# A change to a kernel

A Trainium2 kernel in raw Bass. Each change is traced through the code before it is run; then its result is given, and at the end why.

## The inputs

From the reference program:

~~~python
D_MODEL = 1024
BATCH = 1
SEQ = 2048
DEPTH = 1
HEAD_DIM = 64
MIX_WIDTH = D_MODEL
A_WIDTH = MIX_WIDTH // 4
A_HEADS = A_WIDTH // HEAD_DIM
CHUNK = 128
B_WIDTH = MIX_WIDTH // 2
B_HEADS = B_WIDTH // HEAD_DIM
B_KV_HEADS = B_HEADS // 4
KV_WIDTH = B_KV_HEADS * HEAD_DIM
WINDOW = 128
BLOCK = WINDOW
N_BUCKETS = 32
MAX_DISTANCE = 128
C_WIDTH = MIX_WIDTH - A_WIDTH - B_WIDTH
CONV_WIDTH = 31
IN_WIDTH = 2 * A_WIDTH + B_WIDTH + 2 * KV_WIDTH + 2 * C_WIDTH
N_EXPERTS = 32
N_GROUPS = 4
EXPERTS_PER_GROUP = N_EXPERTS // N_GROUPS
TOP_K = 2
D_EXPERT = D_MODEL // 2
MOE_BLOCK = 128
ALPHA = (2 * DEPTH) ** 0.25
BETA = (8 * DEPTH) ** -0.25
LN_EPS = 1e-5
ADA_SCALE = 0.2
NEG_INF = -1e30
kernel_name = 'hybrid_gmlp_swa_conformer_grouped_moe_encoder'
_drawn_inputs = setup_inputs
def setup_inputs(seed: int = 0) -> dict:
    key = jax.random.key(seed)
    ks = iter(jax.random.split(key, 40))
    def nrm(shape, s=1.0):
        return s * jax.random.normal(next(ks), shape, jnp.float32)
    L = DEPTH
    return {
        'x': nrm((BATCH, SEQ, D_MODEL)),
        'c': nrm((BATCH, D_MODEL)),
        'ada_w': nrm((L, D_MODEL, 6 * D_MODEL), ADA_SCALE * D_MODEL ** -0.5),
        'ada_b': nrm((L, 6 * D_MODEL), 0.02),
        'w_in': nrm((L, D_MODEL, IN_WIDTH), D_MODEL ** -0.5),
        'b_in': nrm((L, IN_WIDTH), 0.02),
        'gmlp_ln_g': 1.0 + nrm((L, A_WIDTH), 0.02),
        'gmlp_ln_b': nrm((L, A_WIDTH), 0.02),
        'gmlp_ws': nrm((L, A_HEADS, CHUNK, CHUNK), CHUNK ** -0.5),
        'gmlp_bs': 1.0 + nrm((L, A_HEADS, CHUNK), 0.02),
        'attn_sink': nrm((L, B_HEADS), 0.5),
        'conv_w': nrm((L, CONV_WIDTH, C_WIDTH), CONV_WIDTH ** -0.5),
        'conv_b': nrm((L, C_WIDTH), 0.02),
        'conv_ln_g': 1.0 + nrm((L, C_WIDTH), 0.02),
        'conv_ln_b': nrm((L, C_WIDTH), 0.02),
        'w_out': nrm((L, MIX_WIDTH, D_MODEL), BETA * MIX_WIDTH ** -0.5),
        'b_out': nrm((L, D_MODEL), 0.02),
        'ln_mix_g': 1.0 + nrm((L, D_MODEL), 0.02),
        'ln_mix_b': nrm((L, D_MODEL), 0.02),
        'w_gate': nrm((L, N_EXPERTS, D_MODEL, D_EXPERT), D_MODEL ** -0.5),
        'w_up': nrm((L, N_EXPERTS, D_MODEL, D_EXPERT), D_MODEL ** -0.5),
        'w_down': nrm((L, N_EXPERTS, D_EXPERT, D_MODEL), BETA * D_EXPERT ** -0.5),
        'ln_ffn_g': 1.0 + nrm((L, D_MODEL), 0.02),
        'ln_ffn_b': nrm((L, D_MODEL), 0.02),
        'rel_bias': nrm((N_BUCKETS, B_HEADS), 0.5),
        'router_w': nrm((D_MODEL, N_EXPERTS), D_MODEL ** -0.5),
        'router_bias': nrm((N_EXPERTS,), 0.01),
    }
def setup_inputs(seed=0):
    import zlib
    import numpy as np
    out = dict(_drawn_inputs(seed))
    spreads = {}
    factors = {'gmlp_ln_g': 3.631,
     'gmlp_ln_b': 4.599,
     'gmlp_bs': 3.406,
     'attn_sink': 8.0,
     'conv_ln_g': 3.731,
     'conv_ln_b': 6.593,
     'ln_ffn_g': 2.827,
     'ln_ffn_b': 2.91}
    for name, (base, spread) in spreads.items():
        noise = np.random.default_rng([zlib.crc32(name.encode()), seed]).standard_normal(out[name].shape)
        drawn = base * np.exp(spread * noise) if base else spread * noise
        out[name] = __import__('jax').numpy.asarray(drawn.astype(out[name].dtype))
    for name, factor in factors.items():
        out[name] = (out[name] * factor).astype(out[name].dtype)
    return out
~~~

## The kernel

This version passes the check below. Parts that the changes do not touch are left out, as marked.

~~~python
import math
from contextlib import ExitStack
import numpy as np
import concourse.bass as bass
from concourse import mybir
ALU = mybir.AluOpType
ACT = mybir.ActivationFunctionType
AX = mybir.AxisListType
F32 = mybir.dt.float32
F32R = mybir.dt.float32r
I32 = mybir.dt.int32
P = 128
# ... lines 13 to 15 left out
DC = D // P
# ... lines 17 to 19 left out
C_W, TAPS = 256, 31
HALO = TAPS // 2
CC = C_W // P
# ... lines 23 to 36 left out
HALF = 512
# ... lines 38 to 44 left out
WORD, N_ALL = range(TABLE_ROWS)
WORD_MAX = 16 * E - 1
# ... lines 47 to 133 left out
GATE, VALUE, SGU_V, SGU_U, KEY, VAL, QUERY = range(7)
CHUNK_KINDS = ((GATE, VALUE), (GATE, VALUE), (SGU_V, SGU_V), (SGU_U, SGU_U), (KEY, VAL), (QUERY, QUERY),
               (QUERY, QUERY))
CHUNK_PAIRS = len(CHUNK_KINDS)
CHUNKS = 2 * CHUNK_PAIRS
PER_HALF = 4 * CHUNK_PAIRS
UNITS = 2 * PER_HALF
MACROS = SEQ // HALF
QPAIRS = B_HEADS // 2
EDGE = 32
SPAN = SEQ // 2
CONV_FIRST = (0, SPAN - EDGE // 2)
CONV_COUNT = (SPAN - EDGE // 2, SPAN + EDGE // 2)
LN_WINDOWS = (((0, 512), (512, 496)), ((0, 352), (352, 344), (696, 344)))
# ... lines 148 to 155 stand in the diff
ADA_AHEAD = 2
WO_AT = 17
WO_ROWS = DC + 1
def unit_of(n):
    h, r = divmod(n, PER_HALF)
    return h, r // 4, r % 4 // 2, r % 2
def kind_of(n):
    _, p, _, side = unit_of(n)
    return CHUNK_KINDS[p][side]
def filled_by(n):
# ... lines 166 to 174 left out
def project_tokens(nc, io, keep):
    with ExitStack() as ctx:
        def sb(name, shape, dt=F32):
            return ctx.enter_context(nc.sbuf_tensor(name, shape, dt))
        def sem(name):
            keep["done_semaphores"].append(nc.alloc_semaphore(name=name))
# ... lines 181 to 185 left out
        x_raw = keep["x_raw"]
# ... lines 187 to 191 left out
        sig = sb("sig", [P, 2, HALF])
        y_win = sb("y_win", [P, CC, EDGE + SPAN + EDGE // 2])
        conv = sb("conv", [P, CC, SPAN + EDGE // 2])
# ... lines 195 to 198 left out
        cat_stage = sb("cat_stage", [P, 2, 2, HALF])
# ... lines 200 to 207 left out
        mod = sb("mod", [P, 2 * DC])
        mod_rows = sb("mod_rows", [P, 2, HALF])
        b_in = sb("b_in_cols", [P, CHUNKS])
        g_ws = sb("g_ws", [P, A_HEADS, P])
        g_bs = sb("g_bs_rows", [P, A_HEADS, P])
        g_gain = sb("g_gain", [P, 2])
        g_shift = sb("g_shift", [P, A_W])
        g_bias = sb("g_bias", [P, 2, P])
        cw = sb("cw", [P, CC, TAPS + 3])
        relb = sb("relb", [N_BUCKETS + 1, B_HEADS])
        onehot = v_nat[0:N_BUCKETS + 1, 0:2, :].rearrange("p a b -> p (a b)")
# ... lines 219 to 224 stand in the diff
                    conv[:, :, :].rearrange("p a b -> p (a b)")[:, 0:2 * D]]
        wo_stage = [x[:, :, :].rearrange("p a b -> p (a b)") for x in (gelu_v, v_nat)]
        wo_stage_hi = gelu_u[:, :, :].rearrange("p a b -> p (a b)")
        gain1 = tmp[:, :, :].rearrange("p a b -> p (a b)")
        ada_late = [x_raw[:, 4 * i:4 * i + 4, :].rearrange("p a b -> p (a b)") for i in range(2)]
        banks = [ctx.enter_context(nc.psum_tensor(f"proj_bank{b}", [P, HALF], F32)) for b in range(8)]
        V_BANKS, MIX_BANKS, VAL_BANK, ADA_BANK = (3, 4), (5, 6), 3, 7
        consts_landed, params_landed = sem("consts_landed"), sem("params_landed")
        ada_landed = [sem(f"ada_landed_{i}") for i in range(ADA_RING)]
        ada_used, ada_copied, ada_summed, mod_ready = (
# ... lines 235 to 246 left out
        x_landed = [sem(f"x_landed_{i}") for i in range(4)]
        x_mod_act, x_mod_dve, x_high, x_low = sem("x_mod_act"), sem("x_mod_dve"), sem("x_high"), sem("x_low")
        w_landed = [sem(f"w_landed_{i}") for i in range(2)]
        w_high, w_low = sem("w_high"), sem("w_low")
        filled, act_emptied, dve_emptied, kq_high = (
            sem("proj_filled"), sem("act_emptied"), sem("dve_emptied"), sem("kq_high"))
# ... lines 253 to 256 left out
        val_filled, val_emptied = sem("val_filled"), sem("val_emptied")
        conv_steps, dve_steps = sem("conv_steps"), sem("dve_steps")
        mean_filled, cen_ready, sq_ready, var_filled, std_ready, norm_ready, silu_ready = (
            sem("mean_filled"), sem("cen_ready"), sem("sq_ready"), sem("var_filled"), sem("std_ready"),
            sem("norm_ready"), sem("yc_silu_ready"))
        cat_high, cat_low = sem("cat_high"), sem("cat_low")
        cat_stored = [sem(f"cat_stored_{i}") for i in range(2)]
        q_bias_ready = sem("q_bias_ready")
        late_cat = [cat_stage[:, 0], cat_stage[:, 1], gelu_v, gelu_u, tmp, sig]
        late_cat_high, late_cat_low, yc_stored = sem("late_cat_high"), sem("late_cat_low"), sem("yc_stored")
# ... lines 267 to 273 stand in the diff
            h, m = divmod(macro, 2)
            return h * (4 + 2 * len(LN_WINDOWS[0])) + 2 * m + c
        def yc_index(h, w, c):
            return ya_index(2 * h + 1, 1) + 1 + 2 * w + c
        N_STAGED = ya_index(3, 1) + 1
        def chunk_of(h, p, side):
            return CHUNKS * h + 2 * p + side
        def next_pair(h, p):
            return (h, p + 1) if p + 1 < CHUNK_PAIRS else (h + 1, 0)
        def y_source(h, c, tap):
            first = EDGE + CONV_FIRST[h] - SPAN * h - HALO + tap
            return y_win[:, c, first:first + CONV_COUNT[h]]
        def conv_cols(h, w):
            a, n = LN_WINDOWS[h][w]
# ... lines 288 to 290 left out
        def _(sp):
# ... lines 292 to 300 left out
            def load_pair(k):
                if k >= 4:
                    sp.wait_ge(x_low, x_at(1, k - 4))
                for macro in range(2):
                    sp.dma_start(raw_x(macro, k), io["xT"][macro, :, HALF * k:HALF * (k + 1)]
                                 ).then_inc(x_landed[k % 4], 16)
            def load_w(h, p, side):
                c = chunk_of(h, p, side)
                if c >= 2:
                    sp.wait_ge(w_low, c - 1)
# ... lines 311 to 317 stand in the diff
                if i < 2:
                    sp.wait_ge(x_low, x_at(0, 4 * i + 3))
                else:
                    sp.wait_ge(late_used, i - 1)
                sp.dma_start(ada_late[i % 2], io["ada_w"][DC + i]).then_inc(late_landed[i % 2], 16)
            def store_cat(index, dst):
                sp.wait_ge(cat_low, index + 1)
                for hl in range(2):
                    sp.dma_start(dst(hl), cat_stage[:, index % 2, hl, 0:dst(hl).shape[-1]] if len(dst(hl).shape) == 2
                                 else cat_stage[:, index % 2, hl, :].rearrange("p (t c) -> p t c", c=P)
                                 ).then_inc(cat_stored[index % 2], 16)
            def store_ya(macro):
                for c in range(2):
                    store_cat(ya_index(macro, c), lambda hl: io["ya"][4 * macro:4 * macro + 4, :, c, hl, :].rearrange(
                        "t p n -> p t n"))
            def store_yc(h, w):
                a, n = LN_WINDOWS[h][w]
                a += CONV_FIRST[h]
                for c in range(CC):
                    store_cat(yc_index(h, w, c), lambda hl: io["yc"][:, c, hl, a:a + n])
            def store_late_yc(w):
                a, n = LN_WINDOWS[1][w]
                a += CONV_FIRST[1]
                for c in range(CC):
                    sp.wait_ge(late_cat_low, CC * w + c + 1)
                    sp.dma_start(io["yc"][:, c, :, a:a + n], late_cat[CC * w + c][:, :, 0:n]).then_inc(yc_stored, 16)
# ... lines 344 to 367 left out
            for n in range(UNITS):
                h, p, m, side = unit_of(n)
                r = n % PER_HALF
# ... lines 371 to 380 left out
                if h == 0 and r in (13, 21):
                    part = 0 if r == 13 else 1
                    sp.wait_ge(rows_ready, part + 1)
                    sp.dma_start(io["mods"][2 * part:2 * part + 2, :].rearrange("a (b n) -> (a b) n", n=HALF),
                                 mod_rows[0:P:32, part, :]).then_inc(rows_stored, 16)
                if h == 0 and r == 20:
                    sp.wait_ge(toe_stored, 16)
                    sp.dma_start(io["toe"].ap(), io["toe_row"].unsqueeze(1).to_broadcast([B_HEADS, P, 4 * P])
                                 ).then_inc(toe_spread, 16)
                if h == 0 and r == 19:
# ... lines 391 to 403 stand in the diff
                    sp.dma_start(keep["x_raw"][:, 0:B_HEADS * BAND // HALF, :].rearrange("p a b -> p (a b)").rearrange(
                        "p (h n) -> p h n", h=B_HEADS),
                        bass.AP(io["toe"], 0, [[4 * P - 1, P], [4 * P * P, B_HEADS], [1, BAND]])
                        ).then_inc(keep["band_landed"], 16)
                    for t in range(2):
                        for slot in range(2):
                            sp.wait_ge(q_stored[slot], 16 * units_up_to(PER_HALF - 1, (QUERY,)))
                        sp.dma_start(keep["q_tile"][:, t].rearrange("p a b c -> p (a b c)").bitcast(F32),
                                     io["q"][t].rearrange("p a b c -> p (a b c)")).then_inc(keep["q_landed"][t], 16)
            store_late_yc(0)
# ... lines 414 to 416 left out
            for slot in range(2):
                sp.wait_ge(cat_stored[slot], 16 * N_STAGED)
                sp.wait_ge(q_stored[slot], 16 * units_up_to(UNITS - 1, (QUERY,)))
# ... lines 420 to 422 left out
        def _(pe):
# ... lines 424 to 440 left out
            def project_first(k):
                for n in (0, 1, 2, 3) if k < DC - 1 else FIRST:
# ... lines 443 to 446 left out
                    if side == 0:
                        pe.wait_ge(x_low, x_at(m, k))
# ... lines 449 to 471 left out
            def project(n):
# ... lines 473 to 480 left out
                for k in range(DC):
                    if p == 0 and side == 0:
                        pe.wait_ge(x_low, DC * macro + k + 1)
# ... lines 484 to 496 left out
            def transpose_sgu(macro):
                pe.wait_ge(act_emptied, units_up_to(PER_HALF * (macro // 2) + 9 + 2 * (macro % 2), EMPTIED_BY_ACT))
# ... lines 499 to 524 left out
            def transpose_val(macro):
                pe.wait_ge(act_emptied, units_up_to(PER_HALF * (macro // 2) + 17 + 2 * (macro % 2), EMPTIED_BY_ACT))
# ... lines 527 to 532 left out
            def conv_mean(h):
                pe.wait_ge(conv_steps, CC * TAPS * (h + 1))
# ... lines 535 to 540 left out
                for w in range(len(LN_WINDOWS[h])):
                    n = LN_WINDOWS[h][w][1]
                    for c in range(CC):
                        last = mm(banks[LN_BANKS[w]][:, 0:n], C["mean_c"], conv[:, c, conv_cols(h, w)],
                                  start=(c == 0), stop=(c == CC - 1))
                    last.then_inc(mean_filled, 1)
            def conv_var(h):
                for w in range(len(LN_WINDOWS[h])):
                    n = LN_WINDOWS[h][w][1]
                    pe.wait_ge(sq_ready, windows_before(h, w) + 1)
                    for c in range(CC):
                        last = mm(banks[LN_BANKS[w]][:, 0:n], C["mean_c"], y_win[:, c, conv_cols(h, w)],
                                  start=(c == 0), stop=(c == CC - 1))
                    last.then_inc(var_filled, 1)
            for n in range(len(FIRST), UNITS):
                project(n)
                h, r = divmod(n, PER_HALF)
# ... lines 558 to 577 left out
        def _(dve):
# ... lines 579 to 596 left out
            def finish_mod(k):
                dve.wait_ge(ada_summed, k + 1)
                stt(mod[:, :].rearrange("p (s k) -> p s k", s=2)[:, :, k], banks[MOD_BANKS[k % 2]][:, 0:2], C_W / 32,
# ... lines 600 to 608 left out
            def modulate_next(k):
                dve.wait_ge(x_landed[k % 4], 32 * (k // 4 + 1))
                dve.wait_ge(mod_ready, k + 1)
                ts(raw_x(1, k), raw_x(1, k), mod[:, DC + k:DC + k + 1], mod[:, k:k + 1], ALU.mult, ALU.add
                   ).then_inc(x_mod_dve, 1)
            def split_x(macro, k):
                dve.wait_ge(x_high, x_at(macro, k))
                low(x_lo[macro % 2][:, k, :], raw_x(macro, k), x_hi[macro % 2][:, k, :].bitcast(F32)
                    ).then_inc(x_low, 1)
# ... lines 618 to 628 left out
                if k + 1 < DC:
                    finish_mod(k + 1)
            dve.wait_ge(ada_used, DC)
            nc.vector.memset(y_win[:, :, 0:EDGE], 0.0).then_inc(dve_steps, steps.one())
            nc.vector.memset(y_win[:, :, EDGE + SPAN:], 0.0).then_inc(dve_steps, steps.one())
            def convolve(h):
                for c in range(CC):
                    for tap in range(TAPS):
                        done = CC * TAPS * h + TAPS * c + tap
                        out = conv[:, c, 0:CONV_COUNT[h]]
# ... lines 639 to 644 stand in the diff
                        else:
                            dve.wait_ge(conv_steps, done)
                            stt(out, y_source(h, c, tap), cw[:, c, tap:tap + 1], out, ALU.mult, ALU.add
                                ).then_inc(conv_steps, 1)
                        yield tap
            def normalise_sgu(macro):
                dve.wait_ge(vT_filled, macro + 1)
                for i in range(4):
                    bank = banks[V_BANKS[i // 2]]
                    last = nc.vector.bn_stats(v_stat[:, i, :], bank[:, (i % 2) * A_W:(i % 2 + 1) * A_W])
# ... lines 655 to 674 left out
            def gate_sgu(macro):
                dve.wait_ge(mix_filled, macro + 1)
                dve.wait_ge(act_emptied, units_up_to(PER_HALF * (macro // 2) + 13 + 2 * (macro % 2), EMPTIED_BY_ACT))
# ... lines 678 to 684 left out
                    tt(gelu_u[:, c, :], tmp[:, c, :], gelu_u[:, c, :], ALU.mult).then_inc(ya_ready, 1)
                for c in range(2):
                    index = ya_index(macro, c)
                    dve.wait_ge(cat_high, index + 1)
                    low(cat_stage[:, index % 2, 1, :].bitcast(F32R), gelu_u[:, c, :], cat_stage[:, index % 2, 0, :]
                        ).then_inc(cat_low, 1)
            def centre(h):
                for w in range(len(LN_WINDOWS[h])):
                    n, at = LN_WINDOWS[h][w][1], windows_before(h, w)
                    dve.wait_ge(mean_filled, at + 1)
# ... lines 695 to 702 stand in the diff
                    nc.vector.reciprocal(std[:, cols], std[:, cols]).then_inc(dve_steps, steps.one())
                    after()
                    tt(conv[:, :, cols], conv[:, :, cols], std[:, cols].unsqueeze(1).to_broadcast([P, CC, n]),
                       ALU.mult).then_inc(norm_ready, 1)
            def split_late_yc(w):
                n = LN_WINDOWS[1][w][1]
                for c in range(CC):
                    dve.wait_ge(late_cat_high, CC * w + c + 1)
# ... lines 711 to 718 stand in the diff
                        dve.wait_ge(cat_high, index + 1)
                        low(cat_stage[:, index % 2, 1, 0:n].bitcast(F32R), conv[:, c, conv_cols(h, w)],
                            cat_stage[:, index % 2, 0, 0:n]).then_inc(cat_low, 1)
            for h in range(2):
                taps = convolve(h)
                for r in range(PER_HALF):
                    n = PER_HALF * h + r
                    _, p, m, side = unit_of(n)
                    macro, kind, bank = 2 * h + m, kind_of(n), banks[bank_of(n)]
                    if n == UNITS - 1:
# ... lines 729 to 731 left out
                    bias = b_in[:, chunk:chunk + 1]
                    if kind == VALUE:
                        if h == 1 and p == 0 and m == 0:
                            dve.wait_ge(var_filled, len(LN_WINDOWS[0]))
# ... lines 736 to 740 left out
                        stt(y_win[:, p, at:at + HALF], bank[:, :], bias, sig[:, m, :], ALU.add, ALU.mult
                            ).then_inc(dve_emptied, 1)
                    elif kind == KEY:
                        dve.wait_ge(kq_high, units_up_to(n, (KEY, QUERY)))
                        cols = slice(HALF * macro, HALF * (macro + 1))
                        stt(k_all[:, 1, cols], bank[:, :], bias, k_all[:, 0, cols].bitcast(F32), ALU.add,
                            ALU.subtract).then_inc(dve_emptied, 1)
                    elif kind == QUERY:
                        dve.wait_ge(kq_high, units_up_to(n, (KEY, QUERY)))
                        dve.wait_ge(q_bias_ready, 1)
                        slot = (units_up_to(n, (QUERY,)) - 1) % 2
                        stt(q_stage[:, slot, 1, :].bitcast(F32R), bank[:, :], bias, q_stage[:, slot, 0, :], ALU.add,
# ... lines 753 to 785 left out
                        normalise_sgu(2 * h)
                        next(taps)
                        finish_sgu(2 * h)
                    if r == 12:
                        normalise_sgu(2 * h + 1)
                        next(taps)
                        finish_sgu(2 * h + 1)
                    if r == 13:
                        gate_sgu(2 * h)
                    if r == 15:
# ... lines 796 to 807 stand in the diff
        @block.scalar
        def _(act):
            af = nc.scalar.activation
            act.dma_start(b_in[:, :], io["b_in"]).then_inc(consts_landed, 16)
            act.wait_ge(consts_landed, 16 * N_CONSTS)
            af(ada_sig[:, :], ada_c[:, :], ACT.Sigmoid).then_inc(ada_sig_ready, 1)
            act.wait_ge(toe_filled, 1)
            nc.scalar.mul(toe, banks[4][0:B_HEADS, :], -1.0).then_inc(toe_ready, 1)
            def split_w(h, p, side):
                c = chunk_of(h, p, side)
                act.wait_ge(w_landed[side], 16 * (c // 2 + 1))
                if c >= 2:
                    act.wait_ge(filled, filled_by(PER_HALF * (c - 2 >= CHUNKS) + 4 * ((c - 2) % CHUNKS // 2) + 2 + side))
                if CHUNK_KINDS[p][side] == QUERY:
                    nc.scalar.mul(w_hi[side][:, :, :], w_raw[side][:, :, :], MINUS_SCALE).then_inc(w_high, 1)
                else:
# ... lines 824 to 830 stand in the diff
            split_w(0, 0, 0)
            split_w(0, 0, 1)
            for k in range(DC):
                act.wait_ge(mod_ready, k + 1)
                act.wait_ge(x_landed[k % 4], 32 * (k // 4 + 1))
                af(x_raw[:, k, :], x_raw[:, k, :], ACT.Identity, bias=mod[:, k:k + 1],
                   scale=mod[:, DC + k:DC + k + 1]).then_inc(x_mod_act, 1)
                act.wait_ge(x_mod_act, k + 1)
                split_x(0, k)
                act.wait_ge(x_mod_dve, k + 1)
# ... lines 841 to 847 left out
            def high_ya(macro):
                for c in range(2):
                    index = ya_index(macro, c)
                    act.wait_ge(ya_ready, 2 * macro + c + 1)
                    if index >= 2:
                        act.wait_ge(cat_stored[index % 2], 32 * (index // 2))
                    nc.scalar.copy(cat_stage[:, index % 2, 0, :].bitcast(F32R), gelu_u[:, c, :]).then_inc(cat_high, 1)
            def square(h):
                for w in range(len(LN_WINDOWS[h])):
                    act.wait_ge(cen_ready, windows_before(h, w) + 1)
                    af(y_win[:, :, conv_cols(h, w)], conv[:, :, conv_cols(h, w)], ACT.Square).then_inc(sq_ready, 1)
            def root(h):
                for w in range(len(LN_WINDOWS[h])):
# ... lines 861 to 868 stand in the diff
                    for c in range(CC):
                        last = af(conv[:, c, cols], conv[:, c, cols], ACT.Silu, bias=cw[:, c, TAPS + 2:TAPS + 3],
                                  scale=cw[:, c, TAPS + 1:TAPS + 2])
                    last.then_inc(silu_ready, 1)
                    act.wait_ge(silu_ready, at + 1)
                    for c in range(CC):
                        index = yc_index(h, w, c)
                        act.wait_ge(cat_stored[index % 2], 32 * (index // 2))
                        nc.scalar.copy(cat_stage[:, index % 2, 0, 0:n].bitcast(F32R), conv[:, c, cols]
                                       ).then_inc(cat_high, 1)
            def late_silu(w):
                cols, n, at = conv_cols(1, w), LN_WINDOWS[1][w][1], windows_before(1, w)
                act.wait_ge(norm_ready, at + 1)
                for c in range(CC):
                    last = af(conv[:, c, cols], conv[:, c, cols], ACT.Silu, bias=cw[:, c, TAPS + 2:TAPS + 3],
                              scale=cw[:, c, TAPS + 1:TAPS + 2])
                last.then_inc(silu_ready, 1)
                if w == 0:
                    for slot in range(2):
                        act.wait_ge(cat_stored[slot], 16 * N_STAGED)
                else:
                    act.wait_ge(vT_filled, MACROS)
                    act.wait_ge(cat_low, N_STAGED)
                    act.wait_ge(dve_emptied, units_up_to(PER_HALF + 7, EMPTIED_BY_DVE))
                act.wait_ge(silu_ready, at + 1)
                for c in range(CC):
                    nc.scalar.copy(late_cat[CC * w + c][:, 0, 0:n].bitcast(F32R), conv[:, c, cols]
                                   ).then_inc(late_cat_high, 1)
            for n in range(UNITS):
                h, p, m, side = unit_of(n)
                r = n % PER_HALF
                if n == UNITS - 2:
                    late_silu(0)
                if n == UNITS - 1:
                    late_silu(1)
                    late_silu(2)
# ... lines 905 to 910 stand in the diff
                    af(sig[:, m, :], bank[:, :], ACT.Sigmoid, bias=bias).then_inc(act_emptied, 1)
                elif kind == SGU_V:
                    if macro > 0:
                        act.wait_ge(vT_filled, macro)
                    if macro == 2:
                        act.wait_ge(wo_hi_stored, 16 * WO_ROWS)
                        act.wait_ge(wo_lo_stored[0], 16 * (WO_ROWS - WO_ROWS // 2))
                    act.wait_ge(filled, filled_by(n))
                    af(gelu_v[:, side, :], bank[:, :], ACT.Gelu_apprx_tanh, bias=bias).then_inc(act_emptied, 1)
                elif kind == SGU_U:
                    if macro > 0:
                        act.wait_ge(cat_low, ya_index(macro - 1, side) + 1)
                    act.wait_ge(filled, filled_by(n))
                    af(gelu_u[:, side, :], bank[:, :], ACT.Gelu_apprx_tanh, bias=bias).then_inc(act_emptied, 1)
                elif kind == KEY:
                    act.wait_ge(filled, filled_by(n))
                    af(k_all[:, 0, HALF * macro:HALF * (macro + 1)], bank[:, :], ACT.Identity, bias=bias
                       ).then_inc(kq_high, 1)
                elif kind == VAL:
# ... lines 930 to 932 left out
                    af(val_T[:, :], bank[:, :], ACT.Identity, bias=bias).then_inc(act_emptied, 1)
                elif kind == QUERY:
# ... lines 935 to 939 left out
                    af(q_stage[:, at % 2, 0, :].bitcast(F32R), bank[:, :], ACT.Identity, bias=bias
# ... lines 941 to 944 left out
                    k = (n - WO_AT) // 2
                    act.wait_ge(wo_scaled, k + 1)
                    if k > 0:
                        act.wait_ge(wo_hi_stored, 16 * k)
                    nc.scalar.copy(wo_stage_hi.bitcast(F32R) if k < DC else wo_stage_hi, wo_stage[k % 2]
                                   ).then_inc(wo_high, 1)
                if h == 0 and r in (22, 23):
                    for k in range(DC // 2 * (r - 22), DC // 2 * (r - 21)):
                        modulate(2, k)
                if h == 0 and r == 25:
# ... lines 955 to 963 stand in the diff
                    high_ya(2 * h)
                if r == 15:
                    high_ya(2 * h + 1)
                if r == 18:
                    keep_val(2 * h)
                if r == 20:
                    keep_val(2 * h + 1)
                if r == 24:
# ... lines 972 to 979 stand in the diff
            for macro in range(MACROS):
                pool.wait_ge(v_eps_ready, macro + 1)
                ps.tensor_tensor(v_rstd[:, :], v_var[:, :], C["minus_half"].to_broadcast([P, 4]), ALU.pow
                                 ).then_inc(v_rstd_ready, 1)
                if macro == 1:
                    pool.wait_ge(cat_low, ya_index(1, 1) + 1)
                    pool.wait_ge(rows_stored, 16)
                    pool.dma_start(gain1, io["mods"][0:1, :].to_broadcast([P, D])).then_inc(gain_landed, 16)
                    pool.wait_ge(mix_filled, 2)
                    def load_wo(k):
# ... lines 990 to 1003 left out
def attend_tokens(nc, io, keep):
    with ExitStack() as ctx:
        def sb(name, shape, dt=F32):
            return ctx.enter_context(nc.sbuf_tensor(name, shape, dt))
        def sem(name):
            return ctx.enter_context(nc.semaphore(name))
# ... lines 1010 to 1014 left out
        band_bias = keep["x_raw"][:, 0:B_HEADS * BAND // HALF, :].rearrange("p a b -> p (a b)").rearrange(
# ... lines 1016 to 1062 left out
        S = [ctx.enter_context(nc.psum_tensor(f"psum_scores{g}", [P, HALF], F32)) for g in range(2)]
# ... lines 1064 to 1074 left out
        x_landed = [sem(f"x_tile_landed_{i}") for i in range(2)]
# ... lines 1076 to 1111 left out
        def _(sp):
# ... lines 1113 to 1117 left out
            def load_out(t):
# ... lines 1119 to 1126 left out
                sp.dma_start(x_tile[:, t % 2, :], io["x"][t]).then_inc(x_landed[t % 2], 16)
            experts = keep["expert_tiles"]
            def load_first(e, tile, weights, landed, pieces):
# ... lines 1130 to 1132 left out
                for piece in range(pieces):
                    if e > 0:
                        sp.wait_ge(keep[landed][piece], 16 * e)
                    sp.dma_start(expert_piece(tile, piece), io[weights][pieces * e + piece]
                                 ).then_inc(keep[landed][piece], 16)
# ... lines 1138 to 1326 left out
        def _(dve):
# ... lines 1328 to 1359 left out
            def add_bias(t):
                dve.wait_ge(x_landed[t % 2], 16 * (t // 2 + 1))
# ... lines 1362 to 1392 left out
            def modulate(t):
                dve.wait_ge(xn_ready, t + 1)
                if t > 0:
                    dve.wait_ge(h2_stored, 16 * t)
                    dve.wait_ge(h2T_filled, 2 * t)
                tt(h2[:, :], xn[:, :], h2_gain[:, :], ALU.mult).then_inc(h2_steps, 1)
                dve.wait_ge(h2_steps, t + 1)
                tt(h2[:, :], h2[:, :], h2_shift[:, :], ALU.add).then_inc(h2_ready, 1)
# ... lines 1401 to 1604 left out
            for s in range(TILES + 1):
# ... lines 1606 to 1609 left out
                for i in range(QPAIRS):
# ... lines 1611 to 1616 left out
                    if i == 1 and scaled is not None:
                        modulate(scaled)
# ... lines 1619 to 1641 left out
            modulate(LAST - 1)
# ... lines 1643 to 1659 left out
        def _(act):
            af = nc.scalar.activation
# ... lines 1662 to 1669 left out
            def exponentials(t, i):
# ... lines 1671 to 1673 left out
                for g in range(KV_HEADS):
                    h = QPAIRS * g + i
                    act.wait_ge(scores_read, B_HEADS * t + 2 * i + g + 1)
                    af(probs[:, h, 0:n], probs[:, h, 0:n], ACT.Exp, bias=neg_max[:, h:h + 1], scale=-1.0,
                       accum_out=p_sum[:, h:h + 1]).then_inc(exp_ready, 1)
            def normalise(t, pairs):
                n = P * len(blocks_of_tile(t))
                act.wait_ge(p_inv_ready, t + 1)
                for i in pairs:
                    for g in range(KV_HEADS):
                        h = QPAIRS * g + i
                        af(probs[:, h, 0:n], probs[:, h, 0:n], ACT.Copy, scale=p_inv[:, h:h + 1]
                           ).then_inc(probs_ready, 1)
            for s in range(STEPS):
# ... lines 1688 to 1693 left out
                if z is not None:
                    act.wait_ge(sink_arg_ready, z + 1)
                    act.wait_ge(exp_ready, B_HEADS * (z + 1))
                    af(sink_exp[:, :], sink_arg[:, :], ACT.Exp).then_inc(sink_exp_ready, 1)
# ... lines 1698 to 1719 left out
                if out is not None and out < LAST:
# ... lines 1721 to 1724 left out
                    af(xn[:, :], r[:, :], ACT.Identity, bias=r_stat[:, 16:17], scale=r_stat[:, 15:16]
                       ).then_inc(xn_ready, 1)
                if route_of is not None:
# ... lines 1728 to 1730 left out
                    af(sc[:, route_of // 2 % 2, route_of % 2, :], M[:, 0:E], ACT.Exp, scale=-1.0
                       ).then_inc(sc_ready, 1)
            af(sink_exp[:, :], sink_arg[:, :], ACT.Silu)
# ... lines 1734 to 1788 left out
def expert_tiles(nc):
    with ExitStack() as ctx:
        def sb(name, shape, dt=F32):
            return ctx.enter_context(nc.sbuf_tensor(name, shape, dt))
# ... lines 1793 to 1798 left out
def expert_piece(tile, piece):
    return tile[:, PIECE * piece:PIECE * (piece + 1), :].rearrange("p a b -> p (a b)")
def run_experts(nc, io, keep):
    with ExitStack() as ctx:
        def sb(name, shape, dt=F32):
            return ctx.enter_context(nc.sbuf_tensor(name, shape, dt))
        def sem(name):
            return ctx.enter_context(nc.semaphore(name))
# ... lines 1807 to 1854 left out
        def raw_chunk(raw, slot, k):
            return raw[:, bass.ds(slot, 1), k, :].rearrange("p a b -> p (a b)")
        def blocks(engine, but=0):
# ... lines 1858 to 1870 left out
        def _(sp):
# ... lines 1872 to 1875 left out
            def load_gate_up(e):
                for piece in range(DC // PIECE):
                    sp.wait_ge(gu_landed[piece], 16 * e)
                    if e > GU_SLOTS:
                        sp.wait_ge(gu_freed, e - GU_SLOTS + 1)
                    sp.dma_start(expert_piece(gu_raw[:, (e - 1) % GU_SLOTS], piece), io["w_gate_up"][DC // PIECE * e + piece]
                                 ).then_inc(gu_landed[piece], 16)
            def load_down(e):
                for piece in range(EC // PIECE):
                    sp.wait_ge(down_landed[piece], 16 * e)
                    if e > DOWN_SLOTS:
                        sp.wait_ge(down_freed, e - DOWN_SLOTS + 1)
                    sp.dma_start(expert_piece(down_raw[:, e % DOWN_SLOTS], piece), io["w_down"][EC // PIECE * e + piece]
                                 ).then_inc(down_landed[piece], 16)
# ... lines 1890 to 1968 left out
        def _(pe):
# ... lines 1970 to 1993 left out
            def down(j):
                pe.wait_ge(h_turned, j + 1)
                pe.wait_ge(y_ready, j + 1)
                for piece in range(EC // PIECE):
                    pe.wait_ge(down_landed[piece], 16)
# ... lines 1999 to 2011 left out
        def _(act):
            af = nc.scalar.activation
            def copy_gate_up(e, slot, j, chunks):
                for k in chunks:
                    act.wait_ge(gu_landed[k // PIECE], 16 * (e + 1))
                    act.wait_ge(gu_chunk_done, DC * j + (k + 1))
                    nc.scalar.copy(gu_now[:, k, :], raw_chunk(gu_raw, slot, k)).then_inc(gu_by_act, 1)
            def copy_down(e, slot, j):
                for c in DOWN_BY_ACT:
                    act.wait_ge(down_landed[c // PIECE], 16 * (e + 1))
                    act.wait_ge(down_chunk_done, EC * j + (c + 1))
                    nc.scalar.copy(down_now[:, c, :], raw_chunk(down_raw, slot, c)).then_inc(down_by_act, 1)
            def silu(j):
                act.wait_ge(gu_chunk_done, DC * (j + 1))
                if not isinstance(j, int) or j > 0:
                    act.wait_ge(hidden_ready, j)
                af(gate_silu[:, :], GU[:, 0:P], ACT.Silu).then_inc(silu_ready, 1)
# ... lines 2029 to 2035 left out
            def step(j):
                next_first, first, expert, slot = parts_of(table_value(act, WORD, j, 0, WORD_MAX))
                keep_x(j + 1)
                with act.If(next_first > 0):
                    copy_gate_up(expert + 1, slot, j, GU_BY_ACT[:2])
                silu(j)
                with act.If(next_first > 0):
                    copy_gate_up(expert + 1, slot, j, GU_BY_ACT[2:])
# ... lines 2044 to 2051 left out
            def add_up(t):
# ... lines 2053 to 2055 left out
                af(down_raw[:, 0, 2, :], late(t), ACT.Copy, accum_out=sums[:, t:t + 1]).then_inc(sum_ready, 1)
            def negate_mean(t):
                act.wait_ge(sum_ready, t + 1)
                af(minus_mean[:, t:t + 1], sums[:, t:t + 1], ACT.Copy, scale=-1.0 / D).then_inc(mean_ready, 1)
            def square(t):
# ... lines 2061 to 2063 left out
                af(down_raw[:, 0, 3, :], late(t), ACT.Square, bias=minus_mean[:, t:t + 1],
                   accum_out=squares[:, t:t + 1]).then_inc(squares_ready, 1)
            def variance(t):
                act.wait_ge(squares_ready, t + 1)
                af(var_eps[:, t:t + 1], squares[:, t:t + 1], ACT.Identity, bias=C["eps"], scale=1.0 / D
                   ).then_inc(var_ready, 1)
            act.wait_ge(first_list_landed, 16 * QUARTERS)
            af(first_index[:, :], first_list[:, 0:1], ACT.Identity, bias=C["quarter"]).then_inc(first_quartered, 1)
# ... lines 2072 to 2099 left out
        def _(dve):
# ... lines 2101 to 2112 left out
            def copy_gate_up(e, slot, j, chunks):
                for k in chunks:
                    dve.wait_ge(gu_landed[k // PIECE], 16 * (e + 1))
                    dve.wait_ge(gu_chunk_done, DC * j + (k + 1))
                    copy(gu_now[:, k, :], raw_chunk(gu_raw, slot, k)).then_inc(gu_by_dve, 1)
            def copy_down(e, slot, j):
                for c in DOWN_BY_DVE:
                    dve.wait_ge(down_landed[c // PIECE], 16 * (e + 1))
                    dve.wait_ge(down_chunk_done, EC * j + (c + 1))
                    copy(down_now[:, c, :], raw_chunk(down_raw, slot, c)).then_inc(down_by_dve, 1)
# ... lines 2123 to 2146 left out
            def step(j):
                next_first, first, expert, slot = parts_of(table_value(dve, WORD, j, 0, WORD_MAX))
                with dve.If(next_first > 0):
                    copy_gate_up(expert + 1, slot, j, GU_BY_DVE[:2])
                turn_x(j + 1)
                hide(j)
                with dve.If(next_first > 0):
                    copy_gate_up(expert + 1, slot, j, GU_BY_DVE[2:])
# ... lines 2155 to 2195 left out
def build(nc, io):
    with ExitStack() as ctx:
        keep = {
            name: ctx.enter_context(nc.sbuf_tensor(name, shape, dt))
# ... lines 2200 to 2205 left out
        keep["gate_up_landed"] = [ctx.enter_context(nc.semaphore(f"gate_up_landed_{piece}"))
                                  for piece in range(DC // PIECE)]
        keep["down_landed"] = [ctx.enter_context(nc.semaphore(f"down_landed_{piece}"))
                               for piece in range(EC // PIECE)]
        keep["ids_scattered"] = [ctx.enter_context(nc.semaphore(f"ids_scattered_{i}")) for i in range(2)]
        with ExitStack() as mixing:
            keep["k_all"] = mixing.enter_context(nc.sbuf_tensor("k_all", [P, 2, SEQ], F32R))
            keep["v_all"] = mixing.enter_context(nc.sbuf_tensor("v_all", [P, TILES, KV_W], F32))
            keep["x_raw"] = mixing.enter_context(nc.sbuf_tensor("x_raw", [P, DC, HALF], F32))
            keep["q_tile"] = mixing.enter_context(nc.sbuf_tensor("q_tile", [P, 2, QPAIRS, 2, P], F32R))
            keep["band_landed"] = mixing.enter_context(nc.semaphore("band_landed"))
            keep["q_landed"] = [mixing.enter_context(nc.semaphore(f"q_landed_{i}")) for i in range(2)]
# ... lines 2218 to 2220 left out
def kernel(**inputs):
# ... lines 2222 to 2248 left out
    arrays = {
# ... lines 2250 to 2266 left out
        "cw": conv.reshape(TAPS + 3, CC, P).transpose(2, 1, 0),
# ... lines 2268 to 2293 left out
    io["yc"] = nc.dram_tensor("yc_kept", (P, CC, 2, SEQ), F32, kind="Internal").ap()
# ... lines 2295 to 2304 left out
~~~

## The check

Each version is built for the chip and then run in the instruction-level simulator with its race detector on. The run must end, and the outputs must be finite and agree with the reference within bounds. A version can fail by a data race, a semaphore race, a deadlock, NaN or inf, wrong values, a read of memory that it has not written, or a refusal by the build. The simulator fills memory that was never written with NaN and refuses most reads of bytes that still belong to an earlier tile.

## Change 1, to the kernel above

~~~diff
--- before.py
+++ after.py
@@ -148,8 +148,8 @@
 LN_BANKS = (7, 4, 5)
 TAPS_AT = ({4: 4, 5: 4, 6: 4, 7: 4, 8: 4, 9: 4, 10: 3, 11: 4, 12: 2, 13: 3, 14: 4, 15: 3, 16: 4, 17: 4, 18: 2, 19: 3,
             20: 2, 21: 2, 22: 2},
-           {4: 3, 5: 3, 6: 3, 7: 3, 8: 4, 9: 4, 10: 2, 11: 3, 12: 1, 13: 2, 14: 3, 15: 2, 16: 4, 17: 4, 18: 3, 19: 4,
-            20: 3, 21: 4, 22: 4, 23: 3})
+           {5: 3, 6: 3, 7: 3, 8: 4, 9: 4, 10: 3, 11: 4, 12: 2, 13: 2, 14: 4, 15: 2, 16: 4, 17: 4, 18: 4, 19: 4,
+            20: 3, 21: 3, 22: 3, 23: 3})
 ADA_AT = 4
 MOD_BANKS = (5, 6)
 FIRST = (0, 2, 1, 3)
@@ -219,6 +219,9 @@
         toe = v_nat[0:B_HEADS, 2:4, :].rearrange("p a b -> p (a b)")
         ada_rows = gelu_v[:, 0, 0:2 * P]
         x_next = [tmp[:, 0, :], tmp[:, 1, :], gelu_u[:, 0, :], gelu_u[:, 1, :]]
+        x_last = [cat_stage[:, 0, 0, :], cat_stage[:, 0, 1, :], cat_stage[:, 1, 0, :], cat_stage[:, 1, 1, :],
+                  sig[:, 0, :], sig[:, 1, :], x_raw[:, 0, :], x_raw[:, 1, :]]
+        x_last_pieces = [cat_stage[:, 0, :, :], cat_stage[:, 1, :, :], sig[:, :, :], x_raw[:, 0:2, :]]
         ada_ring = [q_stage[:, :, :, :].rearrange("p a b c -> p (a b c)"),
                     cat_stage[:, :, :, :].rearrange("p a b c -> p (a b c)"),
                     y_win[:, :, :].rearrange("p a b -> p (a b)")[:, 0:2 * D],
@@ -267,7 +270,9 @@
         def x_at(macro, k):
             return 2 * k + macro + 1 if macro < 2 else DC * macro + k + 1
         def raw_x(macro, k):
-            return x_next[k % 4] if macro == 1 else x_raw[:, k, :]
+            if macro == 1:
+                return x_next[k % 4]
+            return x_last[k] if macro == 3 else x_raw[:, k, :]
         def windows_before(h, w):
             return sum(len(LN_WINDOWS[i]) for i in range(h)) + w
         def ya_index(macro, c):
@@ -311,7 +316,8 @@
                 sp.dma_start(w_raw[side][:, :, :].rearrange("p a b -> p (a b)"), io["w_in"][2 * p + side]
                              ).then_inc(w_landed[side], 16)
             def load_x(macro, piece):
-                sp.dma_start(x_raw[:, 2 * piece:2 * piece + 2, :].rearrange("p a b -> p (a b)"),
+                dst = x_last_pieces[piece] if macro == 3 else x_raw[:, 2 * piece:2 * piece + 2, :]
+                sp.dma_start(dst.rearrange("p a b -> p (a b)"),
                              io["xT"][macro, :, 2 * HALF * piece:2 * HALF * (piece + 1)]
                              ).then_inc(x_landed[piece], 16)
             def load_late(i):
@@ -391,13 +397,18 @@
                     for piece in range(4):
                         sp.wait_ge(late_used, 2 * DC - 1 + piece // 2)
                         load_x(2, piece)
+                if h == 0 and r == 22:
+                    for slot in range(2):
+                        sp.wait_ge(cat_stored[slot], 16 * (ya_index(1, 1) + 1))
+                    for piece in range(3):
+                        sp.wait_ge(x_landed[piece], 64 + 16)
+                        load_x(3, piece)
                 if h == 0 and r == 27:
-                    for piece in range(4):
-                        sp.wait_ge(x_low, 2 * DC + 2 * (piece + 1))
-                        load_x(3, piece)
-                if h == 1 and r == 1:
-                    for w in range(len(LN_WINDOWS[0])):
-                        store_yc(0, w)
+                    sp.wait_ge(x_low, x_at(2, 1))
+                    sp.wait_ge(x_landed[3], 64 + 16)
+                    load_x(3, 3)
+                if h == 1 and r in (3, 5):
+                    store_yc(0, (r - 3) // 2)
                 if h == 1 and r == 6:
                     sp.wait_ge(toe_spread, 16)
                     sp.wait_ge(x_low, DC * MACROS)
@@ -639,6 +650,8 @@
                         if tap == 0:
                             after()
                             dve.wait_ge(params_landed, 16 * N_PARAMS)
+                            if h == 1:
+                                dve.wait_ge(cat_low, yc_index(0, len(LN_WINDOWS[0]) - 1, CC - 1) + 1)
                             dve.wait_ge(dve_emptied, units_up_to(PER_HALF * h + 4 * c + 3, EMPTIED_BY_DVE))
                             ts(out, y_source(h, c, 0), cw[:, c, 0:1], cw[:, c, TAPS:TAPS + 1], ALU.mult, ALU.add
                                ).then_inc(conv_steps, 1)
@@ -695,8 +708,8 @@
                     tt(conv[:, :, conv_cols(h, w)], conv[:, :, conv_cols(h, w)],
                        banks[LN_BANKS[w]][:, 0:n].unsqueeze(1).to_broadcast([P, CC, n]), ALU.subtract
                        ).then_inc(cen_ready, 1)
-            def invert(h):
-                for w in range(len(LN_WINDOWS[h])):
+            def invert(h, windows):
+                for w in windows:
                     n, at = LN_WINDOWS[h][w][1], windows_before(h, w)
                     cols = conv_cols(h, w)
                     dve.wait_ge(std_ready, at + 1)
@@ -711,8 +724,8 @@
                     stage = late_cat[CC * w + c]
                     low(stage[:, 1, 0:n].bitcast(F32R), conv[:, c, conv_cols(1, w)], stage[:, 0, 0:n]
                         ).then_inc(late_cat_low, 1)
-            def split_yc(h):
-                for w in range(len(LN_WINDOWS[h])):
+            def split_yc(h, windows):
+                for w in windows:
                     n = LN_WINDOWS[h][w][1]
                     for c in range(CC):
                         index = yc_index(h, w, c)
@@ -796,12 +809,14 @@
                         gate_sgu(2 * h + 1)
                     if r == 24:
                         centre(h)
-                    if r == 27 and h == 0:
-                        invert(h)
+                    if h == 0 and r == 26:
+                        invert(0, (0,))
+                    if h == 1 and r == 1:
+                        invert(0, (1,))
                     if r == 25 and h == 1:
-                        invert(h)
-                    if h == 1 and r == 0:
-                        split_yc(0)
+                        invert(1, range(len(LN_WINDOWS[1])))
+                    if h == 1 and r in (2, 4):
+                        split_yc(0, ((r - 2) // 2,))
                     for _ in range(TAPS_AT[h].get(r, 0) - (1 if r in (10, 12) else 0)):
                         next(taps)
             split_late_yc(2)
@@ -824,7 +839,7 @@
                     nc.scalar.copy(w_hi[side][:, :, :], w_raw[side][:, :, :]).then_inc(w_high, 1)
             def modulate(macro, k):
                 act.wait_ge(x_landed[k // 2], 64 + 16 * (macro - 1))
-                af(x_raw[:, k, :], x_raw[:, k, :], ACT.Identity, bias=mod[:, k:k + 1],
+                af(raw_x(macro, k), raw_x(macro, k), ACT.Identity, bias=mod[:, k:k + 1],
                    scale=mod[:, DC + k:DC + k + 1]).then_inc(x_mod_act, 1)
             def split_x(macro, k):
                 nc.scalar.copy(x_hi[macro % 2][:, k, :], raw_x(macro, k)).then_inc(x_high, 1)
@@ -861,8 +876,8 @@
                     act.wait_ge(var_filled, windows_before(h, w) + 1)
                     af(std[:, conv_cols(h, w)], banks[LN_BANKS[w]][:, 0:LN_WINDOWS[h][w][1]], ACT.Sqrt,
                        bias=C["eps"]).then_inc(std_ready, 1)
-            def silu(h):
-                for w in range(len(LN_WINDOWS[h])):
+            def silu(h, windows):
+                for w in windows:
                     cols, n = conv_cols(h, w), LN_WINDOWS[h][w][1]
                     at = windows_before(h, w)
                     act.wait_ge(norm_ready, at + 1)
@@ -905,6 +920,8 @@
                 kind, bank, macro = kind_of(n), banks[bank_of(n)], 2 * h + m
                 bias = b_in[:, 2 * p + side:2 * p + side + 1]
                 if kind == GATE:
+                    if n == PER_HALF:
+                        act.wait_ge(x_low, x_at(3, 5))
                     if n >= 4:
                         act.wait_ge(dve_emptied, units_up_to(n - 3 if p == 1 else n - PER_HALF + 5, EMPTIED_BY_DVE))
                     act.wait_ge(filled, filled_by(n))
@@ -955,9 +972,13 @@
                     act.wait_ge(x_mod_act, BEFORE_X2 + DC)
                     for k in range(DC):
                         split_x(2, k)
+                if h == 0 and r in (24, 26):
+                    for k in range(3 * (r == 26), 3 + 3 * (r == 26)):
+                        modulate(3, k)
                 if h == 0 and r == 27:
                     for k in range(DC):
-                        modulate(3, k)
+                        if k >= 6:
+                            modulate(3, k)
                         act.wait_ge(x_mod_act, BEFORE_X2 + DC + k + 1)
                         split_x(3, k)
                 if r == 13:
@@ -972,8 +993,8 @@
                     square(h)
                 if r == 25:
                     root(h)
-                if h == 1 and r == 0:
-                    silu(0)
+                if h == 1 and r in (1, 3):
+                    silu(0, ((r - 1) // 2,))
         @block.gpsimd
         def _(pool):
             ps = nc.gpsimd
~~~

### Trace

1. Hunks in diff order.
- `TAPS_AT[1]`: half 1's convolution starts at r 5 instead of r 4, with new counts.
- `x_last`, `x_last_pieces`: macro 3's raw x goes to `cat_stage` (k 0-3), `sig` (k 4, 5) and `x_raw[:, 0:2]` (k 6, 7). `raw_x` and `load_x` follow.
- SP: pieces 0-2 of macro 3 load at r 22 and piece 3 at r 27; `store_yc` runs at half 1 r 3 and r 5.
- `convolve`: tap 0 of half 1 gains a `cat_low` wait.
- `invert`, `split_yc`, `silu` take windows: invert 0 at r 26, invert 1 at half 1 r 1, silu at r 1 and 3, split at r 2 and 4.
- ACT: `modulate` goes through `raw_x`; macro 3 k 0-2 at r 24, k 3-5 at r 26, k 6-7 at r 27; GATE at n = 28 waits `x_low`.

2. Tap count. c = 0: r5-r9 gives 3+3+3+4+4 = 17, then r10 20, r11 24, r12 26, r13 28, r14 32. The rest: r15 34, r16 38, r17 42, r18 46, r19 50, r20 53, r21 56, r22 59, r23 62. Two channels of 31 taps make 62, so the generator neither overruns nor falls short before `centre(1)` at r 24. r 10 and r 12 hold 3 and 2, which leaves 2 and 1 after subtracting the tap taken between `normalise_sgu` and `finish_sgu`.

3. Layout. `cat_stage` is [P,2,2,512] F32 and `sig` is [P,2,512]. Each entry of `x_last_pieces` is [P,2,512], and `"p a b -> p (a b)"` yields 1024, as in the source slice. k = 0, 1 lie in piece 0, 2, 3 in piece 1, 4, 5 in piece 2, 6, 7 in piece 3, so `x_landed[k // 2]` names the right semaphore. The operands are SBUF F32, legal for ACT, DVE and DMA.

4. Can the r 22 load overwrite a staged ya? `ya_index(1,1)` is 3, so the wait is 64 on each slot. Each index adds two stores of 16: slot 0 has indices 0 and 2, slot 1 has 1 and 3, 64 each. Reaching 64 means that all four stores have read their halves, and each store waited on `cat_low`. The Trainium skill states that data has landed only at the full DMA count, which is what this wait takes.

5. Is `sig` idle then? Its last reader in half 0 is the VALUE `stt` at r 7. DVE taps reach c = 1 tap 0 at r 12 (24+3+4 = 31 taps through r 11), which waits `dve_emptied` for units through r 7. Then `gate_sgu(1)` at r 15 raises `cat_low`, which precedes the store SP waited for. The chain reaches the load.

6. `x_landed` values. The pair loads put 2 x 2 x 16 = 64 on each; macro 2 makes 80, macro 3 makes 96. `modulate` waits 64+16 = 80 for macro 2 and 96 for macro 3. SP takes `x_landed[piece] >= 80` before each new load, so macro 3 increments cannot satisfy a macro 2 wait.

7. Piece 3 lands on `x_raw[:, 0:2]`, macro 2's k 0, 1. `x_at(2, 1)` = 18, and the DVE subtraction for k = 1 raises it after waiting for the ACT copy. Both readers have finished. The later band load into `x_raw` still waits `x_low >= 32`.

8. `x_mod_act`: r 24 adds three increments before the r 25 wait of `BEFORE_X2 + DC`. Does that wait now pass on the wrong ones? All increments come from ACT, whose queue is strict FIFO, and the eight of macro 2 are issued first. At r 27 the waits run from `BEFORE_X2 + DC + 1` to `BEFORE_X2 + DC + 8`: k = 0 to 5 were issued earlier and k = 6, 7 directly before their own waits. The order of x remains k = 0 to 7.

9. Who overwrites macro 3's raw x next? `sig[:, 0]` is written by GATE at n = 28, which now waits `x_at(3,5)` = 30, so DVE has read k 0-5. The staging write into `cat_stage` by `silu(0, (0,))` comes later on ACT, at n = 29, with `cat_stored` needing only 64, already reached; the same `x_low` wait covers it. A hang would need DVE's macro 3 split to stand after its n = 29 VALUE. DVE's call sites of that split are left out. ACT issues its side at r 27, before the new wait, so nothing printed closes a cycle.

10. Staging protocol, half 1. Window 0 has indices 4, 5: ACT r 1 copies after `norm_ready >= 1` (DVE r 26), DVE r 2 splits on `cat_high` 5 and 6, SP r 3 stores on `cat_low` 5 and 6. Window 1 has indices 6, 7: ACT r 3 waits `norm_ready >= 2` (DVE r 1) and `cat_stored >= 96`, which SP r 3's stores give. DVE r 4 splits, SP r 5 stores. Each wait points to earlier or same-unit work on another engine. SP's weight loads around r 3 are left out; ACT previously waited at r 0 for SP's r 1 stores, so this spacing asks less of SP. Index 8 at r 13 needs 128: indices 0, 2, 4, 6 supply it.

11. `conv` reuse. Tap 0 of half 1 writes `conv[:, 0]` at r 5. The new wait is `yc_index(0,1,1)+1` = 8, raised by DVE's r 4 splits after `cat_high` 8. ACT's in-place Silu and copies, and DVE's own reads, are therefore over. In between, invert of window 1 touches columns 512-1007 and Silu of window 0 touches 0-511, disjoint.

12. Invert at r 26 needs ACT's root of r 25. ACT's r 25 waits for the PE variance, itself fed by `square` at r 24 and `centre` at r 24. The place of `conv_var` in PE's loop is left out; half 1 already inverts at r 25 behind the same chain. `std` must survive window 1 until half 1 r 1; its declaration is left out, and its printed writers are `root` at r 25 and the reciprocal itself.

13. SP at r 22 needs `store_ya(1)` issued earlier; its call site is left out. The ya rows are ready after r 15, and macro 2's load stands at r 19.

14. No printed line gives a fault. The riskiest new access is the DMA and modulation of x inside `sig` and `cat_stage` next to half 1's GATE and yc staging; `act.wait_ge(x_low, x_at(3, 5))` closes it on the far side and the `cat_stored` 64 wait on the near side. What risk remains is a hang through unseen placement of `store_ya(1)` or DVE's macro 3 split. The forecast is a pass.

Verdict before the run: it passes the check (chance of passing: 82 in 100).

### Result

The version passed the check. It also gave the right result on a Trainium2 chip.

## Why change 1 passed

A near version failed with a data race:

~~~text
RaceCondition: Single-core race (core 0)
WRITE(sig) without proper synchronization with prior op READ(sig) which is DVE instruction #209, but this WRITE is only synchronized with DVE instructions through #202.
Prior Instruction I-2595 : DVE TensorTensor wait:S[x_high]>=29 out=[dt.float32r@x_lo_1_set+2048:[[4096, 128], [1, 512]]] in=[dt.float32@sig_set:[[1024, 128], [1, 512]], dt.float32@x_hi_1_set+2048:[[4096, 128], [1, 512]]] op=AluOpType.subtract  update:S[x_low]++1
[cut]
~~~

From that version to this one:

~~~diff
--- before.py
+++ after.py
@@ -651,4 +651,6 @@
                             after()
                             dve.wait_ge(params_landed, 16 * N_PARAMS)
+                            if h == 1:
+                                dve.wait_ge(cat_low, yc_index(0, len(LN_WINDOWS[0]) - 1, CC - 1) + 1)
                             dve.wait_ge(dve_emptied, units_up_to(PER_HALF * h + 4 * c + 3, EMPTIED_BY_DVE))
                             ts(out, y_source(h, c, 0), cw[:, c, 0:1], cw[:, c, TAPS:TAPS + 1], ALU.mult, ALU.add
@@ -919,4 +921,6 @@
                 bias = b_in[:, 2 * p + side:2 * p + side + 1]
                 if kind == GATE:
+                    if n == PER_HALF:
+                        act.wait_ge(x_low, x_at(3, 5))
                     if n >= 4:
                         act.wait_ge(dve_emptied, units_up_to(n - 3 if p == 1 else n - PER_HALF + 5, EMPTIED_BY_DVE))
~~~

The weakest place is `sig[:, 0, :]`. The change puts macro 3's raw x for k = 4 there, while GATE at n = 28 (`n == PER_HALF`, m = 0) overwrites it with `af(sig[:, m, :], ...)`. GATE's other waits do not cover the reader: `dve_emptied` counts units up to 5, all of half 0, and `filled` for this unit follows PE's waits on `x_low` for macro 2, at most 24. The DVE subtraction for k = 4 raises `x_low` to 29. `act.wait_ge(x_low, x_at(3, 5))` waits for 30, so k = 4 and k = 5 have both been read.

The near version lacks that wait. Its message shows the DVE read: `wait:S[x_high]>=29`, which is x_at(3, 4), output at `x_lo_1_set+2048` (k = 4), input at the start of `sig`. The WRITE was ordered only through DVE #202, the read being #209. The part of the message that is shown does not name the writing instruction. Of the two waits that the repair adds, the `cat_low` one guards `conv`; only the `x_low` one stands before a write to `sig`, and the next write to `sig[:, 0]` is GATE at n = 28.

Before the change macro 3's x lay in `x_raw`, so `sig` had no such reader. The rule comes from the code and the message: a write must be ordered after the last reader, here by a wait that shows the reads of k = 4 and k = 5 done. The wait also precedes `silu(0, (0,))` on ACT, which next overwrites `cat_stage`.

The trace in hindsight. The forecast was right, and by the real cause: step 9 found GATE's write to `sig[:, 0]` and closed it with `x_at(3,5)` = 30, one of the two waits that the near version lacks. Recounted: 62 taps, `cat_stored` 64, 96 and 128, `x_landed` 80 and 96, `x_at(2, 1)` = 18.

Steps 9, 12 and 13 left doubts on unprinted lines: DVE's place for macro 3's split, PE's `conv_var`, the declaration of `std` and the call of `store_ya(1)`. The pass settles that none of them breaks this version in the simulator; the chip run also gave the right result. Step 9 could have added that GATE at n = 30 needs `filled` from macro 3's x, with `x_low` up to 32, which covers `sig[:, 1]` anyway.

To carry over. When a prefetch is moved into a borrowed buffer, find the buffer's next regular writer and check that its waits cover the prefetch's last reader. Waits whose increments all come before that reader do not.
